# A change to a kernel

A Trainium2 kernel in raw Bass. Each change is traced through the code before it is run; then its result is given, and at the end why.

## The inputs

From the reference program:

~~~python
D_MODEL = 1024
BATCH = 1
SEQ = 256
DEPTH = 2
GRID_W = 64
CTX_LEN = 256
HEAD_DIM = 64
ROPE_THETA = 10000.0
Q_BLOCK = 128
MLA_HEADS = 8
MLA_Q_RANK = 256
MLA_KV_RANK = 128
MLA_NOPE = 64
MLA_ROPE = 32
MLA_V = 64
SWA_HEADS = 8
SWA_KV_HEADS = 2
SWA_GROUP = SWA_HEADS // SWA_KV_HEADS
WINDOW = 128
DIFF_HEADS = D_MODEL // (2 * HEAD_DIM)
D_FF = 2816
ALPHA = (2 * DEPTH) ** 0.25
BETA = (8 * DEPTH) ** -0.25
LN_EPS = 1e-5
RMS_EPS = 1e-6
NEG_INF = -1e30
N_EVEN = (DEPTH + 1) // 2
N_ODD = DEPTH // 2
EVEN_Q_SIZES = (MLA_Q_RANK, SWA_HEADS * HEAD_DIM)
EVEN_KV_SIZES = (MLA_KV_RANK, MLA_ROPE, SWA_KV_HEADS * HEAD_DIM, SWA_KV_HEADS * HEAD_DIM)
EVEN_Q_COLS = sum(EVEN_Q_SIZES)
EVEN_IN = EVEN_Q_COLS + sum(EVEN_KV_SIZES)
EVEN_OUT = MLA_HEADS * MLA_V + SWA_HEADS * HEAD_DIM
DIFF_QK_COLS = DIFF_HEADS * 2 * HEAD_DIM
ODD_IN = 3 * DIFF_QK_COLS
ODD_OUT = DIFF_HEADS * 2 * HEAD_DIM
DEPTH_2 = 1
D_MIX = 2 * D_MODEL
D_SSD = D_MIX // 2
D_SC = D_MIX - D_SSD
CHUNK = 128
def setup_inputs(seed=0):
    out = dict(first_inputs(seed))
    for name, value in second_inputs(seed + 1).items():
        if name != "x":
            out[name + "_2"] = value
    return out
def setup_inputs(seed=0):
    import zlib
    import numpy as np
    out = dict(_drawn_inputs(seed))
    spreads = {}
    factors = {'b_mod': 4.126,
     'ffn_conv_b': 6.977,
     'mla_q_norm': 8.0,
     'mla_w_qb': 3.184,
     'mla_kv_norm': 8.0,
     'swa_sink': 8.0,
     'diff_lam_q1': 3.116,
     'diff_lam_k2': 5.614,
     'diff_subln_g': 35.689,
     'sc_norm_2': 3.288,
     'norm_ffn_2': 2.896,
     'router_group_b_2': 33.216,
     'router_expert_b_2': 3.875,
     'norm_final_2': 22.785}
    for name, (base, spread) in spreads.items():
        noise = np.random.default_rng([zlib.crc32(name.encode()), seed]).standard_normal(out[name].shape)
        drawn = base * np.exp(spread * noise) if base else spread * noise
        out[name] = __import__('jax').numpy.asarray(drawn.astype(out[name].dtype))
    for name, factor in factors.items():
        out[name] = (out[name] * factor).astype(out[name].dtype)
    return out
~~~

## The kernel

This version passes the check below. Parts that the changes do not touch are left out, as marked.

~~~python
import math
from contextlib import ExitStack, nullcontext
import numpy as np
import concourse.bass as bass
from concourse import mybir
F32 = mybir.dt.float32
F32R = mybir.dt.float32r
ALU = mybir.AluOpType
ACT = mybir.ActivationFunctionType
AX = mybir.AxisListType
D = 1024
F = 2816
NF = F // 128
S = 256
NT = 272
# ... lines 16 to 25 left out
NL = 256
NQ = NL // 4
# ... lines 28 to 33 left out
HALF = NF // 2
# ... lines 35 to 38 left out
    at, n = {}, 0
# ... lines 40 to 48 left out
        at[name] = (n, cols)
# ... lines 50 to 52 left out
    at, n = {}, 0
# ... lines 54 to 59 left out
        at[name] = (n, cols)
        n += cols
    return at, n
def rope_table(dim):
    row = np.repeat(np.arange(S // 64), 64).astype(np.float32)
# ... lines 65 to 82 left out
    at, n = const_layout()
# ... lines 84 to 121 left out
    for g, first, steps in MOD_GROUPS[l]:
# ... lines 123 to 125 left out
FIRST_TILES = ((0, 128, "kept.qa", 0), (128, 128, "kept.qa", 1), (256, 128, "kept.kv"), (320, 96, "kept.kr"),
               (416, 128, "kept.ks"), (544, 128, "kept.vs"))
FIRST = 672
def chunk_plan():
# ... lines 130 to 151 left out
    for e in range(NP + 1):
        if e < NP:
            p += [(("eg", x, i), 2048) for i in range(2) for x in (e, partner(e))]
        down = [(("ed", x, i), 2048) for i in range(2) for x in (e - 1, partner(e - 1))] if e else []
        up = [(("eu", x, i), 2048) for i in range(2) for x in (e, partner(e))] if e < NP else []
# ... lines 157 to 179 left out
def host_weights(x):
    keys = [k for k, _ in chunk_plan()]
    first = keys.index(("eg", 0, 0))
# ... lines 183 to 252 left out
    at, n = vec_layout()
# ... lines 254 to 289 left out
        self.engine, self.count = engine, {}
    def up(self, name, *key):
        signal = name.split(".")[0]
        assert self.home.setdefault(signal, self.engine) == self.engine, name
        n = self.count[signal] = self.count.get(signal, 0) + 1
        assert self.value.setdefault((name,) + key, n) == n, (name, key)
        return (self.final[signal] if self.final else None), 1
    def at(self, name, *key):
        if not self.final:
            return None, 1
        return self.final[name.split(".")[0]], self.value[(name,) + key]
class Banks:
    def __init__(self):
        self.of = {}
# ... lines 304 to 307 left out
        self.of[key] = self.order.pop(0)
        return self.of[key], self.freed.get(self.of[key])
    def give(self, bank, *mark):
        self.order.append(bank)
        self.freed[bank] = mark
# ... lines 313 to 322 left out
def build(nc, wts, xin, meta, vecs, conds, csts, gains, out):
# ... lines 324 to 326 left out
    index = {key: n for n, (key, _) in enumerate(plan)}
    with ExitStack() as ctx:
        sb = lambda name, shape: ctx.enter_context(nc.sbuf_tensor(name, shape, F32))
        sem = lambda name: ctx.enter_context(nc.semaphore(name))
        X = sb("X", [128, 8, 512])
        XF = X.rearrange("p a b -> p (a b)")
# ... lines 333 to 358 left out
        fold = sb("fold", [128, 8, 8])
        lnc = sb("lnc", [128, 4, 8])
        small = sb("small", [128, 256])
        MT = sb("MT", [128, 128])
# ... lines 363 to 365 left out
        ps = ctx.enter_context(nc.psum_tensor("ps", [128, 8, 512], F32))
# ... lines 367 to 372 left out
        VEC, CST, META, COND = (s_v, 16), (s_c, 16), (s_pool, 16), (s_cd, 16)
        marks, banks, over_banks, chosen = Marks(), Banks(), Banks(), {}
        up, at = marks.up, marks.at
        def V(name, i=0, n=1):
            return vec[:, vat[name][0] + i:vat[name][0] + i + n]
        def C(name, n=None):
            return cst[:, cat[name][0]:cat[name][0] + (n or cat[name][1])]
        def B(*key):
            return ps[:, banks.of[key], :]
        def bank(e, *key):
            b, freed = banks.take(*key)
            if freed:
                e.wait_ge(*at(*freed))
            return b
        ident = C("ident")
        EPS5, EPS6 = C("eps5"), C("eps6")
# ... lines 389 to 433 left out
        def act_high(e, n, ahead=3):
            for i in range(high_at[0], min(n + ahead, len(plan))):
                high_at[0] = i + 1
                if whole[i]:
                    continue
                e.wait_ge(*landed(i))
                if turn[i] >= SPLITS:
                    e.wait_ge(*at("used", chunk_of_turn[turn[i] - SPLITS]))
                e.activation(split_parts(i)[0], raw(i), ACT.Copy).then_inc(*up("high", i))
# ... lines 443 to 450 left out
                e.tensor_tensor(lo, raw(i), hi.bitcast(F32), ALU.subtract).then_inc(*up("low", i))
# ... lines 452 to 457 left out
        def pe_warm(e, b, n, x):
            for _ in range(n):
                e.matmul(ps[:, b, :], x[:, 0:128], x[:, 0:512], start=True, stop=True)
# ... lines 461 to 607 left out
            e.tensor_scalar(lnc[:, 1, :], V(f"{bname}{lg}", 0, 8), ALPHA, None, ALU.mult).then_inc(*up("fold", tag))
# ... lines 609 to 616 left out
        def pe_sums(e, b, ones, x, q, start, stop):
            for g in range(4):
                t = e.matmul(ps[32 * g:32 * g + 32, b, 0:q], C(ones, 32), x[:, q * g:q * g + q], start=start, stop=stop)
            return t
        def pe_spread(e, b, x, q):
            for g in range(4):
                t = e.matmul(ps[:, b, q * g:q * g + q], ident[:, 32 * g:32 * g + 1].to_broadcast([128, 128]), x,
                             start=True, stop=True)
            return t
# ... lines 626 to 649 left out
        def pe_norm(e, N, between=(), warm=None):
            b = bank(e, "mean", N.tag)
            e.wait_ge(*at("variance.mean", N.tag))
            pe_spread(e, b, N.MU, N.q).then_inc(*up("mean", N.tag))
            banks.give(b, "scaled.centered", N.tag, 7)
            for c in between[:1]:
                pe_mod(e, 1, c)
            b = bank(e, "unit_dev", N.tag)
            if warm is not None:
                weights(e, warm)
                pe_warm(e, b, 3, split_parts(warm)[0])
            e.wait_ge(*at("variance.inverse", N.tag))
            pe_spread(e, b, N.RS, N.q).then_inc(*up("mean.unit_dev", N.tag))
            banks.give(b, "scaled", N.tag, 7)
            for c in between[1:]:
                pe_mod(e, 1, c)
        def act_shift(e, N):
            e.wait_ge(*at("moments.shift_sums", N.tag))
            e.activation(N.SH, B("shift_sums", N.tag)[:, 0:N.q], ACT.Copy).then_inc(*up("shift_row", N.tag))
        def square_at(j):
            return 2 - j % 2 if j else 0
        def act_squares(e, N, j):
            tag = N.tag
            e.wait_ge(*(at("center", tag, j) if j < 3 else at("y", tag, j)))
            if j >= 3:
                e.wait_ge(*at("center.squares", tag, j - 2))
            e.activation(N.SQ[:, square_at(j), :], X[:, j, 0:N.n], ACT.Square).then_inc(*up("square", tag, j))
        def dve_add_moments(e, N, j):
            tag, x = N.tag, X[:, j, 0:N.n]
            e.wait_ge(*(at("center", tag, j) if j < 3 else at("y", tag, j)))
            if j > 1:
                e.wait_ge(*at("center.sums", tag, j - 1))
            e.tensor_tensor(N.SUM, N.SUM if j > 1 else X[:, 0, 0:N.n], x, ALU.add).then_inc(*up("center.sums", tag, j))
            e.wait_ge(*at("square", tag, j))
            if j > 1:
# ... lines 685 to 696 stand in the diff
            H = parts(8, n)
            e.wait_ge(*at("fold", tag))
            for j in range(8):
                hb = N.HB[:, j % 3, :]
                e.wait_ge(*at("scaled", tag, j))
                if j >= 3:
                    e.wait_ge(*at("norm_low", tag, j - 3))
                for s, a, z in halves(n):
                    t = e.activation(hb[:, a:z], N.T8[:, j, a:z], ACT.Identity, scale=fold[:, s, j:j + 1],
                                     bias=fold[:, 2 + s, j:j + 1])
                t.then_inc(*up("input", tag, j))
                e.wait_ge(*at("input", tag, j))
                e.activation(H[0][:, j, :], hb, ACT.Copy).then_inc(*up("norm_high", tag, j))
        def act_residual(e, N, y, j, nx):
            e.activation(y[:, j, 0:nx], N.T8[:, j, 0:nx], ACT.Identity, scale=lnc[:, 0, j:j + 1],
                         bias=lnc[:, 1, j:j + 1]).then_inc(*up("residual", N.tag, j))
        def dve_shift(e, N, before):
            e.wait_ge(*at("moments.shift", N.tag))
            for j in range(8):
# ... lines 716 to 722 stand in the diff
            e.wait_ge(*at("variance.mean", tag))
            e.tensor_tensor(N.RS, N.MU, B("moment", tag, 0)[:, 0:q], ALU.mult).then_inc(*up("variance.square", tag))
            e.wait_ge(*at("moments", tag, 7))
            e.wait_ge(*at("variance.square", tag))
            e.tensor_tensor(N.VR, B("moment", tag, 1)[:, 0:q], N.RS, ALU.subtract).then_inc(*up("variance", tag))
            e.wait_ge(*at("root.dev", tag))
            e.reciprocal(N.RS, N.VR).then_inc(*up("variance.inverse", tag))
            e.wait_ge(*at("mean", tag))
            def center(j):
                if j < 8:
                    e.tensor_tensor(y[:, j, :], y[:, j, :], B("mean", tag)[:, 0:n],
                                    ALU.subtract).then_inc(*up("scaled.centered", tag, j))
            center(0)
            center(1)
            e.wait_ge(*at("mean.unit_dev", tag))
# ... lines 738 to 750 stand in the diff
                    e.wait_ge(*at("scaled.centered", tag, j))
                    e.tensor_tensor(N.T8[:, j, :], y[:, j, :], unit, ALU.mult).then_inc(*up("scaled", tag, j))
                    center(j + 2)
                if j:
                    i = j - 1
                    e.wait_ge(*at("norm_high", tag, i))
                    e.tensor_tensor(H[1][:, i, :], N.HB[:, i % 3, :], H[0][:, i, :].bitcast(F32),
                                    ALU.subtract).then_inc(*up("norm_low", tag, i))
        def pe_out_pair(e, key, src, arrive, n, tag):
            c = index[key + (0,)]
            bs = [bank(e, "out", key, m) for m in range(2)]
            two_tiles(e, c, weights(e, c), [ps[:, b, 0:n] for b in bs], src, key + (0,), True, (arrive,))
            for m in range(2):
                banks.give(bs[m], "y", tag, m)
        def pe_out(e, key, nk, src, arrive, n, mt_per, l, tag, mean=True, pair=False, between=()):
# ... lines 766 to 768 left out
            for i in range(1 if pair else 0, 8 // mt_per):
# ... lines 770 to 772 left out
                for m in range(mt_per):
# ... lines 774 to 780 left out
                    t.then_inc(*(up("used", c) if m == mt_per - 1 else up("tile", *key, j)))
# ... lines 782 to 796 left out
        def act_out_sums(e, N, j):
            if j == 0:
                act_shift(e, N)
            elif j == 2:
                for i in range(3):
                    act_squares(e, N, i)
            elif j > 2:
                act_squares(e, N, j)
# ... lines 805 to 811 stand in the diff
                        act_out_sums(e, NORMS[tag], j)
                        if tag == "n10" and j == 2:
                            act_high(e, c, 4)
                    if i == 8 // mt_per - 2:
                        e.activation(small[:, 127:128], EPS5, ACT.Sqrt)
        def dve_out(e, key, n, mt_per, l, gt, tag, nxt):
            added = 1
            for i in range(8 // mt_per):
                c = index[key + (i,)]
                if tag == "n10":
# ... lines 822 to 831 left out
                for m in range(mt_per):
# ... lines 833 to 836 left out
                    e.wait_ge(*(at("used", c) if m == mt_per - 1 else at("tile", *key, j)))
# ... lines 838 to 841 left out
                    if j > 2 and tag in NORMS:
                        e.wait_ge(*at("center", tag, j))
# ... lines 844 to 858 left out
        def pe_ffn(e, F_):
            l, n = F_.l, F_.n
            H = parts(8, n)
            for half in range(2):
                if half == 0:
                    bs = [(bank(e, "gate", l, f), bank(e, "up", l, f)) for f in range(2)]
                    if l:
                        pe_warm(e, bs[0][0], 2, split_parts(index["gu", l, 0])[0])
                    four_tiles(e, [index["gu", l, f] for f in range(2)], [[ps[:, b, 0:n] for b in bf] for bf in bs], H,
                               [("gu", l, f) for f in range(2)], ("norm_low", F_.arrive), ("norm_high", F_.arrive))
                for i in range(HALF):
                    f = HALF * half + i
                    if f < 2:
                        bg, bu = bs[f]
                    else:
                        c = index["gu", l, f]
                        w = weights(e, c)
                        bg, bu = bank(e, "gate", l, f), bank(e, "up", l, f)
                        two_tiles(e, c, w, (ps[:, bg, 0:n], ps[:, bu, 0:n]), H, ("gu", l, f), False)
                    banks.give(bg, "conv", l, f, 1)
# ... lines 879 to 884 stand in the diff
        def through(l, f):
            return index["gu", l, f + 2] + 1 - index["gu", l, f]
        def act_ffn(e, F_, put_off):
            l, n = F_.l, F_.n
            H2 = ffn_parts(n)
            for half in range(2):
                for i in range(HALF):
                    f = HALF * half + i
# ... lines 893 to 899 left out
                    e.activation(F_.T[:, z, :], B("gate", l, f)[:, 0:n], ACT.Identity, scale=V(f"cw{l}", 22 + f),
                                 bias=V(f"cb{l}", f)).then_inc(*up("middle", l, f))
# ... lines 902 to 908 left out
                    if half and i == 0:
                        e.wait_ge(*at("used", index["down", l, 0, 7]))
# ... lines 911 to 916 left out
        def dve_ffn(e, F_, gt_from, fold_next=None):
# ... lines 918 to 920 left out
            for half in range(2):
                for i in range(HALF):
# ... lines 923 to 939 left out
                    e.tensor_tensor(F_.SG[:, z, :], F_.SG[:, z, :], B("up", l, f)[:, 0:n],
                                    ALU.mult).then_inc(*up("gated", l, f))
# ... lines 942 to 944 left out
                    e.tensor_tensor(H2[1][:, i, :], F_.SG[:, z, :], H2[0][:, i, :].bitcast(F32),
                                    ALU.subtract).then_inc(*up("part_low", l, f))
                    if l and i == HALF - 1:
# ... lines 948 to 953 stand in the diff
                key = ("down", l, half)
                dve_out(e, key, n, 1, l, 40, F_.tag if half else key,
                        ("y", ("down", l, 0)) if half else ("residual", gt_from))
        TMP0 = [None]
        turned_keys = []
        def dve_rope(e, key, dst, rows, cos, sin, TMP, arrive=None, tm=None):
# ... lines 960 to 966 left out
            e.stream_shuffle(out=tm, in_=dst[0:rows, 0:256], mask=[i ^ step for i in range(32)]).then_inc(*up("rope.turn", *key))
            e.wait_ge(*at("rope.turn", *key))
            e.tensor_tensor(tm, tm, C(sin)[0:rows, :], ALU.mult).then_inc(*up("rope.sin", *key))
# ... lines 970 to 973 left out
            e.tensor_tensor(dst[0:rows, 0:256], dst[0:rows, 0:256], tm, ALU.add).then_inc(*up("rope", *key))
# ... lines 975 to 979 left out
        QA, SQ, RS, HT = area(2, 512), area(2, 512), area(512), area(3, 512)
# ... lines 981 to 1005 left out
        N10 = Norm("n10", 256)
        XL = X[:, :, 0:256]
        R = XF[:, 0:8 * NT].rearrange("p (a b) -> p a b", a=8)
        top[0] = 0
# ... lines 1010 to 1017 stand in the diff
            pe_block_mod(e, 0)
            w = weights(e, index["abk", 0])
            bs = [bank(e, *name) for _, _, *name in FIRST_TILES]
            pe_warm(e, bs[0], 2, w[0])
            pe_block_turn(e, 0)
            pe_warm(e, bs[0], 2, w[0])
# ... lines 1024 to 1074 left out
        def act_keep(e, dst, m, name, done, n=512):
# ... lines 1076 to 1097 left out
        def act_first_block(e, j):
# ... lines 1099 to 1102 left out
            e.activation(HT[:, j % 3, 256:512], X[:, j, 256:512], ACT.Identity, scale=modv[0][:, 8 + j, 1:2],
                         bias=modv[0][:, j, 1:2]).then_inc(*up("h_high.ctx", j))
# ... lines 1105 to 1306 left out
        def pe_scores(e, j):
            kind, p, lat, qt = UNITS[j]
            bs = [bank(e, "scores", j, s) for s in range(2)]
# ... lines 1310 to 1353 left out
        def act_scores(e, j):
# ... lines 1355 to 1358 left out
            for s in range(2):
# ... lines 1360 to 1363 left out
                for q in range(query_tiles(j)):
                    t = e.activation(PA3[z][s][:, n * q:n * q + n], B("scores", j, s)[:, n * q:n * q + n], ACT.Exp,
                                     bias=column(nm, j, s, q), scale=sc, accum_out=column(sm, j, s, q))
# ... lines 1367 to 1556 left out
        HEADS = (range(6), range(6, 8))
# ... lines 1558 to 1575 left out
        def pe_spread_weights(e, part):
            e.wait_ge(*at("diff_weighed.head", part))
            for h in HEADS[part]:
                b = bank(e, "spread", h)
                for qt in range(2):
                    t = e.matmul(ps[:, b, 128 * qt:128 * qt + 128], weight[:, qt, h:h + 1].to_broadcast([128, 128]),
                                 ident, start=True, stop=True)
# ... lines 1583 to 1654 left out
                    e.scalar_tensor_tensor(out=Qd[:, h, :], in0=Qd[:, h, :], scalar=sg, in1=B("spread", h)[:, 0:256],
                                           op0=ALU.mult, op1=ALU.mult).then_inc(*up("od_unit", h))
# ... lines 1657 to 1676 left out
        def act_diff_scores(e, j, qts=(0, 1)):
            c0, z = 4 * (j % 3), j % 3
            e.wait_ge(*at("diff_max.shift", j))
            for qt in qts:
                for a in range(2):
# ... lines 1682 to 1684 left out
                    e.activation(P3[z][:, qt, :] if a else PAD[:, z, qt, :], B("diff_scores", j, i), ACT.Exp,
                                 bias=nm[:, c0 + i:c0 + i + 1], scale=0.125,
# ... lines 1687 to 1718 left out
        def pe_head_sum(e, h):
            part = int(h >= HEADS[1][0])
            b = bank(e, "head_sums", part) if h == HEADS[part][0] else banks.of["head_sums", part]
            e.wait_ge(*at("diff_exp.square", h))
# ... lines 1723 to 1728 left out
        def act_diff_values(e, h):
# ... lines 1730 to 1732 left out
            e.activation(SQ1, Qd[:, h, :], ACT.Square).then_inc(*up("diff_exp.square", h))
# ... lines 1734 to 1737 left out
        ZS, XC, YC = area(8, NT), area(16, NT), area(8, NL)
# ... lines 1739 to 1745 left out
        spare = XF[:, 8 * NT:]
        CV = spare[:, 0:816].rearrange("p (a b) -> p a b", a=3)
        CG = spare[:, 816:1360].rearrange("p (a b) -> p a b", a=2)
        YS = XC[:, 8:16, LATENT]
        sc_root = spare[:, 1648:1648 + NT]
# ... lines 1751 to 1785 stand in the diff
        def pe_by_token(e, tag, w, n, arrive, b):
            for k in range(8):
                e.wait_ge(*at("normed", arrive, k))
                t = e.matmul(ps[0:n, b, 0:NT], V(w, n * k, n), UB[:, k, :], start=k == 0, stop=k == 7)
            t.then_inc(*up("tokens", tag))
            banks.give(b, "token.row", tag)
        def pe_token_turn(e, tag, n, row):
            b = bank(e, "tokens.turned", tag)
            e.wait_ge(*at("token.row", tag))
# ... lines 1795 to 1799 left out
        def dve_token_row(e, tag, n, row):
            e.wait_ge(*at("tokens", tag))
            e.wait_ge(*at("normed", "mix", 7))
            e.tensor_copy(row[0:n, :], B("tokens", tag)[0:n, 0:NT]).then_inc(*up("token.row", tag))
# ... lines 1804 to 1809 left out
        def pe_win_tile(e, c, m, name):
# ... lines 1811 to 1813 left out
            for k in range(8):
                t = mm3(e, ps[:, b, z:NT], w, slice(256 * k + 128 * m, 256 * k + 128 * m + 128),
                        at_k(YP, k, slice(z, NT)), k, 8)
            t.then_inc(*(up("used", c) if m else up("tile", *name)))
        def win_done(f):
# ... lines 1819 to 1831 stand in the diff
                c = index["win", i]
                if i > 1:
                    weights(e, c)
                for m in range(2):
                    f = 2 * i + m
                    if i > 1:
                        pe_win_tile(e, c, m, ("win", f))
                    banks.give(banks.of["win", f], *(("gate_z", f) if f < 8 else ("conv_x", f - 8, 2)))
                if i == 1:
                    pe_by_token(e, "dt", "wdt", 16, "mix", bank(e, "tokens", "dt"))
# ... lines 1842 to 1865 stand in the diff
                    act_time(e)
                if i:
                    act_win_tiles(e, (2 * i - 2, 2 * i - 1))
        def act_win_tiles(e, fs):
            for f in fs:
                if f < 8:
                    e.wait_ge(*win_done(f))
                    e.activation(ZS[:, f, LATENT], B("win", f)[:, LATENT], ACT.Silu).then_inc(*up("gate_z", f))
# ... lines 1874 to 1878 left out
        def act_win_tap(e, f):
# ... lines 1880 to 1885 left out
            e.activation(CV[:, z, a:NT], B("win", f)[:, a:NT], ACT.Identity, scale=V("scw", 48 + x),
                         bias=V("scb", x)).then_inc(*up("conv_tap", x))
        def act_win_gate(e, f):
# ... lines 1889 to 1892 left out
            e.activation(XC[:, x, a:NT], CV[:, z, a:NT], ACT.Silu).then_inc(*up("xc", x))
        def dve_win_tile(e, f):
# ... lines 1895 to 1900 left out
            for i, a in enumerate((2, 1, 0)):
# ... lines 1902 to 1904 left out
                e.scalar_tensor_tensor(out=CV[:, z, o + sft:NT], in0=B("win", f)[:, o:NT - sft],
                                       scalar=V("scw", 16 * a + x), in1=CV[:, z, o + sft:NT], op0=ALU.mult,
                                       op1=ALU.add).then_inc(*up("conv_x", x, i))
        def dve_win(e):
            def low(j):
# ... lines 1910 to 1916 stand in the diff
                    dve_time(e)
                for f in (2 * i - 2, 2 * i - 1):
                    if f >= 0:
                        dve_win_tile(e, f)
                if i == 1:
                    dve_token_row(e, "dt", 16, sc_root)
        def act_time(e):
# ... lines 1924 to 1926 left out
            e.activation(dab, dab, ACT.Exp, scale=-1.0).then_inc(*up("time", 1))
            e.activation(aex[:, 0:16], V("alog", 0, 16), ACT.Exp)
            e.wait_ge(*at("time", 1))
            e.activation(dtl, dab, ACT.Ln, bias=1.0, scale=1.0).then_inc(*up("time", 2))
# ... lines 1931 to 1945 left out
        def act_sc_tile(e, f):
            x, part = divmod(f, 3)
            if part == 0:
                e.wait_ge(*win_done(24 + f))
                e.activation(YC[:, x, :], B("win", 24 + f)[:, LATENT], ACT.Copy).then_inc(*up("sc_gate.kept", x))
# ... lines 1951 to 1958 left out
        def dve_sc_tile(e, f):
            x, part = divmod(f, 3)
# ... lines 1961 to 1966 left out
            e.tensor_tensor(CG[:, zz, 14:NT], CG[:, zz, 14:NT], B("win", 24 + f)[:, 14:NT],
                            ALU.mult).then_inc(*up("sc_out", x, 0))
# ... lines 1969 to 1993 left out
        def act_sc_root(e, first, last):
# ... lines 1995 to 1997 left out
            e.activation(sc_quarter, B("sc_sum", first)[:, 0:NQ], ACT.Sqrt, bias=EPS6,
                         scale=1.0).then_inc(*up("root.sc", first))
# ... lines 2000 to 2018 left out
        def dve_sc_norm(e, first, last):
            def low(x):
# ... lines 2021 to 2215 left out
        def pe_second_half(e):
            for i in range(12):
                c = index["win", 12 + i]
                weights(e, c)
                for m in range(2):
                    f = 2 * i + m
                    x, part = divmod(f, 3)
                    pe_win_tile(e, c, m, ("win", 24 + f))
# ... lines 2224 to 2436 left out
        squares, mean_square, rstd = area(2, 3), area(2), area(2)
# ... lines 2438 to 2445 left out
        over_g = deep[:, 2 * SLOT:2 * SLOT + 4 * NL].rearrange("p (a b) -> p a b", a=4)
        over_c = deep[:, 2 * SLOT + 4 * NL:2 * SLOT + 5 * NL]
        over_t = deep[:, 3 * SLOT:4 * SLOT].rearrange("p (c f) -> p c f", c=2)
# ... lines 2449 to 2455 stand in the diff
            return gh.unsqueeze(3).to_broadcast([128, 2, 4, 4])
        def dve_route(e):
            e.memset(masks, 0.0).then_inc(*up("route", "zero"))
            e.wait_ge(*at("gathered_act.square", 1, 2))
            e.tensor_reduce(mean_square, squares, AX.X, ALU.add).then_inc(*up("route.square"))
            e.wait_ge(*at("root.tokens"))
            e.reciprocal(rstd, rstd).then_inc(*up("route.unit"))
            e.wait_ge(*at("route.unit"))
# ... lines 2464 to 2472 left out
            e.tensor_tensor(beats, rows.unsqueeze(3).to_broadcast(whole), rows.unsqueeze(4).to_broadcast(whole),
                            ALU.subtract).then_inc(*up("route", "ahead"))
# ... lines 2475 to 2481 left out
            e.tensor_reduce(beaten, beats, AX.X, ALU.add).then_inc(*up("route", "beaten"))
# ... lines 2483 to 2571 left out
        def pe_gather(e, q):
            bs = [bank(e, "gather", q, j) for j in range(2)]
# ... lines 2574 to 2600 left out
        def act_xg(e, q):
            for j in (0, 2):
                e.wait_ge(*at("gather", q, j))
                for i in range(2):
                    t = e.activation(XG[:, 1 - q % 2, 2 * j + i, :], B("gather", q, j)[:, 256 * i:256 * i + 256], ACT.Copy,
                                     scale=V("nffn", 2 * j + i))
# ... lines 2607 to 2971 left out
                e.tensor_copy(over_c, O("spread", x)[:, 0:NL]).then_inc(*up("over_added.cols", x))
# ... lines 2973 to 3001 left out
        def act_last_norm(e):
# ... lines 3003 to 3010 left out
            for n in range(2):
                e.wait_ge(*at("gathered_dve.gained", n, 1))
                o = LAST_OUT[:, 1, 512 * n:512 * n + 512]
                e.activation(o, o, ACT.Copy, scale=last_rstd[:, 1:2]).then_inc(*up("root.out", n))
# ... lines 3015 to 3018 left out
        def dve_last_norm(e):
# ... lines 3020 to 3022 left out
            for c in range(2):
                e.wait_ge(*at("root.last_square", c, 1))
            e.tensor_tensor(last_rstd, last_squares[:, :, 0], last_squares[:, :, 1], ALU.add).then_inc(*up("gathered_dve.last_sum"))
            dve_gain(e, 1, 1)
            e.wait_ge(*at("root.last"))
            e.reciprocal(last_rstd, last_rstd).then_inc(*up("gathered_dve.last_unit"))
# ... lines 3029 to 3033 left out
        def tensor_program(e):
# ... lines 3035 to 3037 left out
            pe_norm(e, N00, MODS_FIRST)
            pe_ffn(e, F0)
            pe_norm(e, N01, MODS_LAST)
            pe_diff_inputs(e)
            pe_diff(e)
            pe_out(e, ("dout",), 8, OD, "od_low", 256, 2, 1, "n10", pair=True,
# ... lines 3044 to 3050 stand in the diff
            pe_routing(e)
            pe_experts(e)
        def scalar_program(e):
# ... lines 3054 to 3057 left out
            act_norm(e, N00, X)
            act_ffn(e, F0, [lambda j=j: act_residual(e, N00, X, j, 512) for j in range(8)])
            act_norm(e, N01, X)
# ... lines 3061 to 3074 left out
        def vector_program(e):
# ... lines 3076 to 3079 left out
            dve_norm(e, N00, X)
            dve_ffn(e, F0, "n00", ("n01", 1, 8, 0, "ln2g", "ln2b", 0))
            dve_norm(e, N01, X)
            dve_mod(e, 1, MODS_LAST[-1])
            dve_mod_end(e)
            dve_diff_inputs(e)
            dve_diff(e)
            dve_fold(e, "n10", 1, 32, 24, "ln1g", "ln1b", 1)
            dve_out(e, ("dout",), 256, 2, 1, 16, "n10", ("residual", "n01"))
# ... lines 3089 to 3095 stand in the diff
            dve_routing(e)
            dve_experts(e)
            dve_last_norm(e)
        offs = np.cumsum([0] + [128 * c for _, c in plan])
        whole_free = {("kvb", 0): ("key_tile", 2), ("qb", 0): ("query_tile", 3), ("qb", 1): ("query_tile", 7),
                      ("kvb", 1): ("key_tile", 6)}
        def slot_free(m):
# ... lines 3103 to 3105 left out
            return at(*whole_free[key]) if whole[m] else at("low", m)
# ... lines 3107 to 3193 left out
        for engine, program in (("PE", tensor_program), ("ACT", scalar_program), ("DVE", vector_program),
                                ("SP", sync_program), ("POOL", pool_program)):
# ... lines 3196 to 3212 left out
            run("PE", tensor_program, e)
# ... lines 3214 to 3238 left out
~~~

## The check

Each version is built for the chip and then run in the instruction-level simulator with its race detector on. The run must end, and the outputs must be finite and agree with the reference within bounds. A version can fail by a data race, a semaphore race, a deadlock, NaN or inf, wrong values, a read of memory that it has not written, or a refusal by the build. The simulator fills memory that was never written with NaN and refuses most reads of bytes that still belong to an earlier tile. The race detector takes semaphore waits and drains, with what follows from them, as order. Queue order serves between TensorE's matmuls and transposes, except in the row-tile case below; on another engine it does not order a compute instruction's write after an earlier compute instruction's read, whatever the distance. It also counts as data races, when nothing orders them, two engines on one PSUM bank and 32-partition quadrant, reads included; two matmuls from different row tiles of one tiling mode into one bank and quadrant; and two Pool instructions in which different Q7 cores both read or both write the same 16 partitions, the cores being counted from each operand's start partition. A wait on an engine's compute instruction covers its earlier compute instructions. Most reads of SBUF or PSUM bytes last written under another tensor's name are refused, padding included.

## Change 1, to the kernel above

~~~diff
--- before.py
+++ after.py
@@ -685,12 +685,80 @@
                 e.wait_ge(*at("center.squares", tag, j - 1))
             e.tensor_tensor(N.SQ[:, 0, :], N.SQ[:, 0, :], N.SQ[:, square_at(j), :],
                             ALU.add).then_inc(*up("center.squares", tag, j))
+            if tag == "n11":
+                dve_add_linear(e, N, j)
+        def dve_joint_sums(e):
+            g, b = V("ln2g1", 0, 8), V("ln2b1", 0, 8)
+            e.wait_ge(*META)
+            e.wait_ge(*at("input", "n10", 7))
+            e.wait_ge(*at("norm_low", "n10", 7))
+            e.scalar_tensor_tensor(out=GB2, in0=g, scalar=2.0, in1=b, op0=ALU.mult, op1=ALU.mult)
+            e.tensor_tensor(fold[:, 1, :], b, b, ALU.mult)
+            e.tensor_tensor(MT_SQUARES, MT[:, :], MT[:, :], ALU.mult).then_inc(*up("fold.squares"))
+            e.wait_ge(*at("fold.squares"))
+            e.tensor_reduce(fold[:, 2, 0:1], GB2, AX.X, ALU.add)
+            e.tensor_reduce(fold[:, 2, 1:2], fold[:, 1, :], AX.X, ALU.add)
+            e.tensor_reduce(META_SUM, MT_SQUARES.rearrange("p (j t) -> p t j", j=8), AX.X, ALU.add).then_inc(*up("fold.sums"))
+        def pe_joint_sums(e):
+            b = bank(e, "joint")
+            e.wait_ge(*at("fold.sums"))
+            e.matmul(ps[:, b, 0:2], C("o1024"), fold[:, 2, 0:2], start=True, stop=True)
+            e.matmul(ps[:, b, 2:18], C("o1024"), META_SUM, start=True, stop=True).then_inc(*up("moments.joint"))
+            banks.give(b, "fold.joint")
+        def dve_joint_copy(e):
+            e.wait_ge(*at("moments.joint"))
+            e.tensor_scalar(LINEAR_MEAN, B("joint")[:, 0:1], -1.0, None, ALU.mult)
+            e.tensor_scalar(SHIFT_MEAN, B("joint")[:, 1:2], 1e-6, None, ALU.add)
+            e.tensor_copy(META_ROOT, B("joint")[:, 2:18]).then_inc(*up("fold.joint"))
+        def dve_add_linear(e, N, j):
+            if j == 1:
+                e.tensor_scalar(LINEAR, X[:, 0, 0:N.n], GB2[:, 0:1], None, ALU.mult).then_inc(*up("center.linear", N.tag, 0))
+            e.wait_ge(*at("center.linear", N.tag, j - 1))
+            e.wait_ge(*(at("center", N.tag, j) if j < 3 else at("y", N.tag, j)))
+            e.scalar_tensor_tensor(out=LINEAR, in0=X[:, j, 0:N.n], scalar=GB2[:, j:j + 1], in1=LINEAR, op0=ALU.mult,
+                                   op1=ALU.add).then_inc(*up("center.linear", N.tag, j))
+        def pe_joint_norm(e, N, warm):
+            tag = N.tag
+            b = bank(e, "mean", tag)
+            e.wait_ge(*at("variance.mean", tag))
+            pe_spread(e, b, N.MU, N.q).then_inc(*up("mean", tag))
+            banks.give(b, "scaled.centered", tag, 7)
+            s = bank(e, "stat", "mix")
+            e.wait_ge(*at("center.linear", tag, 7))
+            for g in range(4):
+                t = e.matmul(ps[32 * g:32 * g + 32, s, NQ:2 * NQ], C("o1024", 32), LINEAR[:, NQ * g:NQ * g + NQ], start=True,
+                             stop=True)
+            t.then_inc(*up("stat.linear"))
+            b = bank(e, "unit_dev", tag)
+            e.wait_ge(*at("variance.inverse", tag))
+            pe_spread(e, b, N.RS, N.q).then_inc(*up("mean.unit_dev", tag))
+            banks.give(b, "scaled", tag, 7)
+        def dve_joint_norm(e, N, y):
+            tag, n, q = N.tag, N.n, N.q
+            e.wait_ge(*at("moments.first", tag, 7))
+            e.tensor_copy(N.MU, B("moment", tag, 0)[:, 0:q]).then_inc(*up("variance.mean", tag))
+            e.wait_ge(*at("variance.mean", tag))
+            e.tensor_tensor(N.RS, N.MU, B("moment", tag, 0)[:, 0:q], ALU.mult).then_inc(*up("variance.square", tag))
+            dve_add_linear(e, N, 7)
+            e.wait_ge(*at("moments", tag, 7))
+            e.wait_ge(*at("variance.square", tag))
+            e.tensor_tensor(N.VR, B("moment", tag, 1)[:, 0:q], N.RS, ALU.subtract).then_inc(*up("variance", tag))
+            e.wait_ge(*at("root.dev", tag))
+            e.reciprocal(N.RS, N.VR).then_inc(*up("variance.inverse", tag))
+            e.wait_ge(*at("mean", tag))
+            for j in range(8):
+                e.tensor_tensor(y[:, j, :], y[:, j, :], B("mean", tag)[:, 0:n],
+                                ALU.subtract).then_inc(*up("scaled.centered", tag, j))
+        def dve_scaled(e, N, y, j):
+            e.wait_ge(*at("scaled.centered", N.tag, j))
+            e.scalar_tensor_tensor(out=N.T8[:, j, :], in0=y[:, j, :], scalar=V("ln2g1", j),
+                                   in1=B("unit_dev", N.tag)[:, 0:N.n], op0=ALU.mult, op1=ALU.mult).then_inc(*up("scaled", N.tag, j))
         def act_norm(e, N, y, full=True):
             tag, n = N.tag, N.n
             e.wait_ge(*at("variance", tag))
             e.activation(N.VR, N.VR, ACT.Sqrt, bias=EPS5, scale=1.0).then_inc(*up("root.dev", tag))
             if tag in ROOT_FIRST:
-                c = index[("dout", 3) if tag == "n10" else ("down", 1, 1, 7)]
+                c = index["dout", 3]
                 act_high(e, c, next_pair(c))
             if not full:
                 return
@@ -716,7 +784,7 @@
                 e.wait_ge(*(at(*before, j) if j > 2 else at("y", N.tag, j)))
                 e.tensor_tensor(X[:, j, 0:N.n], X[:, j, 0:N.n], B("shift", N.tag)[:, 0:N.n],
                                 ALU.subtract).then_inc(*up("center", N.tag, j))
-        def dve_norm(e, N, y, full=True):
+        def dve_norm(e, N, y):
             tag, n, q = N.tag, N.n, N.q
             e.wait_ge(*at("moments.first", tag, 7))
             e.tensor_copy(N.MU, B("moment", tag, 0)[:, 0:q]).then_inc(*up("variance.mean", tag))
@@ -738,13 +806,6 @@
             unit = B("unit_dev", tag)[:, 0:n]
             if tag == "n01":
                 e.wait_ge(*at("used", index["mod", 1, MODS_LAST[0]]))
-            if not full:
-                for j in range(8):
-                    e.wait_ge(*at("scaled.centered", tag, j))
-                    e.scalar_tensor_tensor(out=N.T8[:, j, :], in0=y[:, j, :], scalar=V("ln2g1", j), in1=unit, op0=ALU.mult,
-                                           op1=ALU.mult).then_inc(*up("scaled", tag, j))
-                    center(j + 2)
-                return
             H = parts(8, n)
             for j in range(9):
                 if j < 8:
@@ -805,7 +866,9 @@
         def act_out(e, key, mt_per, tag=None):
             for i in range(8 // mt_per):
                 c = index[key + (i,)]
-                if i < 8 // mt_per - 1 or tag not in ROOT_FIRST:
+                if tag == "n11" and i == 6:
+                    act_high(e, c, index["win", 1] + 1 - c)
+                elif i < 8 // mt_per - 1 or tag not in ROOT_FIRST:
                     act_high(e, c, next_pair(c) if tag and i == 8 // mt_per - 1 else 3)
                 if tag:
                     for j in range(i * mt_per, i * mt_per + mt_per):
@@ -879,6 +942,8 @@
                     banks.give(bu, "gated", l, f)
                     if l == 0 and f in MOD_AT:
                         pe_mod(e, 1, MOD_AT[f])
+                    if l and f == HALF + 4:
+                        pe_joint_sums(e)
                 pe_mod_end(e)
                 pe_out(e, ("down", l, half), HALF, ffn_parts(n), lambda k: ("part_low", l, HALF * half + k), n, 1, l, F_.tag,
                        half == 1)
@@ -948,6 +1013,10 @@
                         dve_low(e, c, 3)
                     if l == 0 and f in MOD_AT:
                         dve_mod(e, 1, MOD_AT[f])
+                    if l and f == HALF + 2:
+                        dve_joint_sums(e)
+                    if l and f == HALF + 6:
+                        dve_joint_copy(e)
                 dve_mod_end(e)
                 if half and fold_next:
                     dve_fold(e, *fold_next)
@@ -1010,8 +1079,11 @@
         F1 = Ffn(1, 256, "n10", "n11")
         top[0] = ARENA - 16 * 256
         N11 = Norm("n11", 256)
+        GB2, LINEAR_MEAN, SHIFT_MEAN = fold[:, 0, :], fold[:, 3, 0:1], fold[:, 3, 1:2]
+        LINEAR, MT_SQUARES = N11.HB[:, 0, :], N11.HB[:, 1, 0:128]
+        META_SUM, META_ROOT, META_UNIT = (N11.HB[:, 2, 16 * i:16 * i + 16] for i in range(3))
         NORMS = {N.tag: N for N in (N00, N01, N10, N11)}
-        ROOT_FIRST = ("n10", "n11")
+        ROOT_FIRST = ("n10",)
         PAIR_AHEAD = {"n00": (2, 3), "n01": (6, 7), "n10": (2,), "n11": (6,)}
         def pe_inputs(e):
             e.wait_ge(*at("cond"))
@@ -1751,35 +1823,57 @@
         sd_root = ZS[:, 7, 0:NQ]
         sc_quarter = sc_root[:, 0:NQ]
         UB = XD.rearrange("p a b -> p (a b)")[:, 0:8 * NT].rearrange("p (a b) -> p a b", a=8)
-        def pe_stat(e, tag, j, sq, warm, x):
-            e.wait_ge(*at("stat_square_act", tag, j))
-            t = pe_sums(e, banks.of["stat", tag], "o1024", sq[:, j, :], NT // 4, j == 0, j == 7)
-            if j == 7:
-                t.then_inc(*up("stat", tag))
-                banks.give(banks.of["stat", tag], "root.stat", tag)
-                pe_warm(e, warm, 5, x)
-                pe_stat_spread(e, tag)
-        def pe_stat_spread(e, tag):
-            b = bank(e, "stat_spread", tag)
-            e.wait_ge(*at("normed.inverse", tag))
-            pe_spread(e, b, STAT_ROWS[tag], NT // 4).then_inc(*up("stat.spread", tag))
-            banks.give(b, "normed", tag, 7)
-        def act_stat_root(e, tag):
-            e.wait_ge(*at("stat", tag))
-            e.activation(STAT_ROWS[tag], B("stat", tag)[:, 0:NT // 4], ACT.Sqrt, bias=EPS6,
-                         scale=1.0).then_inc(*up("root.stat", tag))
-        def dve_stat_norm(e, tag, gname, dst, then):
-            row = STAT_ROWS[tag]
-            e.wait_ge(*at("root.stat", tag))
-            e.reciprocal(row, row).then_inc(*up("normed.inverse", tag))
+        def pe_stat(e, warm, x):
+            s = banks.of["stat", "mix"]
+            for j in range(8):
+                e.wait_ge(*at("stat_square_act", "mix", j))
+                t = pe_sums(e, s, "o1024", ZS[:, j, 16:NT], NQ, j == 0, j == 7)
+            t.then_inc(*up("stat", "mix"))
+            banks.give(s, "normed.mean_square")
+            pe_warm(e, warm, 5, x)
+            b = bank(e, "stat_spread")
+            e.wait_ge(*at("normed.inverse"))
+            e.matmul(ps[:, b, 0:16], ident[:, 0:1].to_broadcast([128, 128]), META_UNIT, start=True, stop=True)
+            for g in range(4):
+                t = e.matmul(ps[:, b, 16 + NQ * g:16 + NQ * g + NQ], ident[:, 32 * g:32 * g + 1].to_broadcast([128, 128]), N11.VR,
+                             start=True, stop=True)
+            t.then_inc(*up("stat.spread"))
+            banks.give(b, "normed", "mix", 7)
+        def dve_stat_norm(e, dst, then):
+            rs, row, linear = N11.RS, N11.VR, N11.SH
+            e.wait_ge(*at("variance.inverse", "n11"))
+            e.tensor_tensor(row, rs, rs, ALU.mult).then_inc(*up("normed.square"))
+            e.wait_ge(*at("stat.linear"))
+            e.scalar_tensor_tensor(out=linear, in0=N11.MU, scalar=LINEAR_MEAN, in1=B("stat", "mix")[:, NQ:2 * NQ], op0=ALU.mult,
+                                   op1=ALU.add).then_inc(*up("normed.linear", 0))
+            e.wait_ge(*at("normed.linear", 0))
+            e.tensor_tensor(linear, linear, rs, ALU.mult).then_inc(*up("normed.linear", 1))
+            e.wait_ge(*at("root.meta"))
+            e.reciprocal(META_UNIT, META_ROOT)
+            e.wait_ge(*at("mean.unit_dev", "n11"))
+            dve_scaled(e, N11, XL, 0)
+            e.wait_ge(*at("stat", "mix"))
+            e.wait_ge(*at("normed.square"))
+            e.wait_ge(*at("normed.linear", 1))
+            e.tensor_tensor(row, B("stat", "mix")[:, 0:NQ], row, ALU.mult).then_inc(*up("normed.part"))
+            e.wait_ge(*at("normed.part"))
+            e.tensor_tensor(row, row, linear, ALU.add).then_inc(*up("normed.mean_square"))
+            for j in (1, 2):
+                dve_scaled(e, N11, XL, j)
+            e.wait_ge(*at("root.stat"))
+            e.reciprocal(row, row).then_inc(*up("normed.inverse"))
+            for j in (3, 4, 5):
+                dve_scaled(e, N11, XL, j)
             e.wait_ge(*at("joined"))
-            e.wait_ge(*at("stat.spread", tag))
+            e.wait_ge(*at("stat.spread"))
             for j in range(8):
                 e.wait_ge(*at("residual", "n11", j))
-                e.scalar_tensor_tensor(out=dst[:, j, :], in0=R[:, j, :], scalar=V(gname, j),
-                                       in1=B("stat_spread", tag)[:, 0:NT], op0=ALU.mult,
-                                       op1=ALU.mult).then_inc(*up("normed", tag, j))
-                if j > 1:
+                e.scalar_tensor_tensor(out=dst[:, j, :], in0=R[:, j, :], scalar=V("nmix", j),
+                                       in1=B("stat_spread")[:, 0:NT], op0=ALU.mult,
+                                       op1=ALU.mult).then_inc(*up("normed", "mix", j))
+                if j < 2:
+                    dve_scaled(e, N11, XL, j + 6)
+                else:
                     then(j - 2)
             then(6)
             then(7)
@@ -1819,13 +1913,10 @@
             c = index["win", f // 2]
             return at("used", c) if f % 2 else at("tile", "win", f)
         def pe_win(e):
-            bank(e, "stat", "mix")
             bs = [[bank(e, "win", 2 * i + m) for m in range(2)] for i in range(2)]
             w = split_parts(index["win", 0])[0]
+            pe_stat(e, bs[0][0], w)
             pe_warm(e, bs[0][0], 4, w)
-            for j in range(8):
-                pe_stat(e, "mix", j, ZS, bs[0][0], w)
-                pe_warm(e, bs[0][0], 1 if j < 7 else 5, w)
             four_tiles(e, [index["win", i] for i in range(2)], [[ps[:, b, 0:NT] for b in bi] for bi in bs], YP,
                        [("win", 0), ("win", 2)], ("u_low",), ("u_high",))
             for i in range(12):
@@ -1842,24 +1933,30 @@
                 if i == 2:
                     pe_token_turn(e, "dt", 16, sc_root)
         def act_joined(e, j):
+            e.wait_ge(*at("scaled", "n11", j))
             e.activation(R[:, j, 16:NT], N11.T8[:, j, :], ACT.Identity, bias=V("ln2b1", j),
                          scale=1.0).then_inc(*up("residual", "n11", j))
         def act_win(e):
+            e.wait_ge(*at("fold.joint"))
+            e.activation(META_ROOT, META_ROOT, ACT.Sqrt, bias=EPS6, scale=1.0).then_inc(*up("root.meta"))
+            for j in range(8):
+                e.wait_ge(*at("scaled.centered", "n11", j))
+                e.activation(ZS[:, j, 16:NT], XL[:, j, :], ACT.Square,
+                             scale=V("ln2g1", j)).then_inc(*up("stat_square_act", "mix", j))
+            act_joined(e, 0)
+            e.wait_ge(*at("normed.mean_square"))
+            e.activation(N11.VR, N11.VR, ACT.Sqrt, bias=SHIFT_MEAN, scale=1.0).then_inc(*up("root.stat"))
+            for j in range(1, 4):
+                act_joined(e, j)
             e.wait_ge(*META)
-            e.activation(ZS[:, :, 0:16], MT.rearrange("p (a b) -> p a b", a=8), ACT.Square)
-            for j in range(8):
-                e.wait_ge(*at("scaled", "n11", j))
-                e.activation(ZS[:, j, 16:NT], N11.T8[:, j, :], ACT.Square, bias=V("ln2b1", j),
-                             scale=1.0).then_inc(*up("stat_square_act", "mix", j))
-            for j in range(2):
-                act_joined(e, j)
-            act_stat_root(e, "mix")
             e.activation(R[:, :, 0:16], MT.rearrange("p (a b) -> p a b", a=8), ACT.Copy).then_inc(*up("joined"))
-            for j in range(2, 8):
+            for j in range(4, 6):
                 act_joined(e, j)
             for j in range(8):
                 e.wait_ge(*at("normed", "mix", j))
                 e.activation(YP[0][:, j, :], UB[:, j, :], ACT.Copy).then_inc(*up("u_high", j))
+                if j < 2:
+                    act_joined(e, j + 6)
             for i in range(12):
                 act_high(e, index["win", i])
                 if i == 3:
@@ -1910,7 +2007,7 @@
                 e.wait_ge(*at("u_high", j))
                 e.tensor_tensor(YP[1][:, j, :], UB[:, j, :], YP[0][:, j, :].bitcast(F32),
                                 ALU.subtract).then_inc(*up("u_low", j))
-            dve_stat_norm(e, "mix", "nmix", UB, low)
+            dve_stat_norm(e, UB, low)
             for i in range(12):
                 dve_low(e, index["win", i])
                 if i == 3:
@@ -2449,7 +2546,6 @@
         over_u = deep[:, 4 * SLOT:5 * SLOT].rearrange("p (k t) -> p k t", k=8)
         def over(a, n=4):
             return a.unsqueeze(2).to_broadcast([128, 2, n])
-        STAT_ROWS = {"mix": sc_root[:, 0:NT // 4]}
         def by_group(x):
             return x.rearrange("p c (g e) -> p c g e", g=4)
         def chosen_group():
@@ -3044,7 +3140,7 @@
                    between=MODS_LATE[:1])
             pe_norm(e, N10, MODS_LATE[1:])
             pe_ffn(e, F1)
-            pe_norm(e, N11, (), index["win", 0])
+            pe_joint_norm(e, N11, index["win", 0])
             pe_win(e)
             pe_second_half(e)
             pe_wout(e)
@@ -3089,7 +3185,7 @@
             dve_norm(e, N10, XL)
             dve_mod(e, 1, MODS_LATE[-1])
             dve_ffn(e, F1, "n10")
-            dve_norm(e, N11, XL, False)
+            dve_joint_norm(e, N11, XL)
             dve_win(e)
             dve_second_half(e)
             dve_wout(e)
~~~

### Trace

1. Hunks in order.
- New `dve_joint_sums`, `pe_joint_sums`, `dve_joint_copy`, `dve_add_linear`, `pe_joint_norm`, `dve_joint_norm`, `dve_scaled`: `fold` rows 0 to 3, `N11.HB`, banks "joint", "mean", "stat", "unit_dev", signals fold, moments, center, stat.
- `act_norm`: the look-ahead key becomes `("dout", 3)` only.
- `dve_norm` loses its `full=False` branch.
- `act_out`: for n11 at i = 6, `act_high` reaches through `("win", 1)`.
- `pe_ffn` calls `pe_joint_sums` at f = 15; `dve_ffn` calls sums at f = 13 and copy at f = 17.
- New aliases in `fold` and `N11.HB`; n11 leaves `ROOT_FIRST`.
- `pe_stat` and `dve_stat_norm` rewritten: bank "stat" columns 0:64 and 64:128, `N11.VR`, `SH`, `RS`.
- `pe_win`, `act_joined`, `act_win`, `dve_win` reordered; `STAT_ROWS` removed; both programs call the joint norm.

2. `fold` reuse. ACT reads `fold[:, s, j]` in `act_norm` for n10. `dve_joint_sums` waits `input n10 7` before overwriting rows 0 and 1, which covers every earlier ACT read. The two first writes precede the instruction that raises `fold.squares`, and that wait covers them before the reduces. `fold.sums` sits on the last reduce and orders the PE reads of `fold[:, 2, 0:2]` and `META_SUM`. `GB2` is written before `fold.squares`, which DVE itself waits, so the later pointer-scalar reads are ordered.

3. Bank "joint". PE writes columns 0:2 and 2:18 with start on both; the second start clears bits, not data, so both results stand. `dve_joint_copy` waits `moments.joint`, and the bank returns under `fold.joint`. PE at f = 15 needs DVE past f = 13, DVE at f = 17 needs PE past f = 15: no cycle. Whether `N11.HB` overlaps live FFN buffers at f = 13 depends on lines left out.

4. `LINEAR` chain. Is the call run once per j? The printed context shows `if tag == "n11": dve_add_linear(e, N, j)` inside `dve_add_moments`, and `dve_joint_norm` also calls it with j = 7. If `dve_add_moments` ran for j = 7, `up("center.linear", "n11", 7)` would be raised twice with different counts and the assert in `Marks.up` would stop the build. The callers are left out. The names `moments.first tag 7` and `moments tag 7` are raised in unprinted PE code, so the range of j is not settled here. Each trip waits `center.linear j-1`; j = 7 waits `y n11 7`. The later in-place centering of `X[:, 7]` follows `root.dev`, not `center.linear 7` directly.

5. That last point as a question: is the read of `X[:, 7]` by `dve_add_linear(7)` ordered before the DVE write `y[:, 7] -= mean`? The linear op precedes the op raising `variance`. ACT waits `variance`, raises `root.dev`, DVE waits it. A wait on a DVE instruction covers earlier DVE ones, so the chain closes it.

6. Bank "stat", linear part. `pe_joint_norm` writes columns 64:128 per quadrant g = 0..3 and raises `stat.linear`. DVE waits `stat.linear`, then reads `B("stat","mix")[:, NQ:2*NQ]` on all 128 partitions and raises `normed.linear 0`.

7. Same bank, squares part. `pe_stat` trip j = 0 waits only `stat_square_act mix 0`, then `pe_sums` writes `ps[32g:32g+32, s, 0:64]` for all four quadrants. The Trainium skill, PSUM — Partial Sum Buffer, states that two engines on one bank and quadrant collide even at disjoint columns, and the check counts that as a race. Is the DVE read of step 6 ordered before this PE write?
- PE's waits since the linear matmuls: a freed mark for "unit_dev", `variance.inverse`, four freed marks for the "win" banks, `stat_square_act 0`.
- `stat_square_act j` follows `scaled.centered n11 j`, raised at the end of `dve_joint_norm`, which precedes `dve_stat_norm` on DVE. ACT's other wait, `fold.joint`, is older still.
- `variance.inverse` also precedes `dve_stat_norm`.
- The freed marks remain. `take` pops the oldest free bank. "mean" is given back under `scaled.centered n11 7`, "unit_dev" under `scaled n11 7`. The first precedes the linear read on DVE. The second follows it.

8. Could a "win" bank carry `scaled n11 7`? `scaled 7` is raised inside the `normed` loop at j = 1, after `stat.spread`, which PE raises at the end of `pe_stat`. A wait on it before `pe_stat` would be a deadlock. Count: eight banks; "stat" is held; "unit_dev" goes to the back of the order. Seven are free if nothing else is held, four win takes use the oldest four, "stat_spread" takes the fifth. "unit_dev" is seventh, so it is not reached. Two further held banks would still leave it to "stat_spread" only at three held; the printed lines show none, "moment" and "shift" releases being left out. So no freed mark later than `normed.linear 0` gates `pe_stat`, and any that did would have to come from `dve_stat_norm`; the only such marks are `scaled n11 7`, `normed.mean_square` and `normed mix 7`.

9. The reverse order: does the DVE read come after all eight PE trips? DVE waits `stat mix` only later, after `dve_scaled(0)`. The read of columns 64:128 comes before that wait. So the DVE read and the PE writes of trips 0..7 have no semaphore between them in either direction: a bank and quadrant conflict on every schedule for the detector.

10. Remaining places.
- `row = N11.VR` rewritten by `rs*rs`: the wait `variance.inverse` covers the reciprocal that read it.
- `N11.SH` as `linear`: earlier PE reads precede `mean`, which DVE waited.
- `META_UNIT`: the reciprocal has no mark, but `normed.inverse` is later on DVE and PE waits it. `META_ROOT` already holds a mean of squares; the root adds `EPS6`.
- Bank "mean": DVE only. Bank "unit_dev": `mean.unit_dev` is waited before `dve_scaled(0)`.
- `R` aliases `XF[:, 0:2176]`, that is X rows 0 to 4. `act_joined(j)` writes flat 272j+16 to 272j+272; X row k live part is 512k to 512k+256. j = 1 writes 288:544 into row 1, needs `scaled 1`: waited. j = 3 writes 832:1088, row 2: `scaled 3` covers. j = 7 writes 1920:2176, row 4: covered. The head copy `R[:, :, 0:16]` touches 544 (row 1), 1088 (row 2), 1632 (row 3), 1904 (row 3 dead part); it follows `act_joined(3)`, whose wait covers `scaled 3`. ACT's own Square reads of XL are covered through `stat mix` and `normed.mean_square` for j ≥ 1; `act_joined(0)` writes X row 0 after ACT's Square read of row 0 with only `scaled 0` waited. `scaled 0` follows `root.meta` and `mean.unit_dev`, neither after `stat_square_act 0`. That is an unordered write after read on ACT, a second race.
- Arithmetic: mean of (g·y·rs + b)² = rs²·mean(g²y²) + rs·(mean(2gb·x) − mu·mean(2gb)) + mean(b²), matching the code.

11. Weighing. The PE write against the DVE read on bank "stat" is unordered on every schedule and comes first; the ACT write after read on X row 0 follows and is of the same kind. A builder assert from step 4 is possible but rests on unseen lines. The forecast is a data race.

Verdict before the run: it fails with a data race (chance of passing: 7 in 100).

### Result

The version failed with a data race.

~~~text
PsumBankConflict: PSUM bank conflict (core 0): PE WRITE(ps) and the earlier DVE READ(ps) both use PSUM bank 4, partitions 0-31, and nothing orders them: the earlier instruction is DVE instruction #1039 and engine PE is only synchronized with DVE instructions through #1030.
Prior Instruction I-5664 : DVE TensorScalarPtr wait:S[stat]>=1 out=[dt.float32@arena_set+16544:[[16800, 128], [1, 64]]] in=[dt.float32@arena_set+16608:[[16800, 128], [1, 64]], dt.float32@fold_set+24:[[64, 128], [1, 1]], dt.float32@ps_set+2112:[[4096, 128], [1, 64]]] op0=AluOpType.mult reverse0=False op1=AluOpType.add reverse1=False apply_transpose=False is_tensor_scalar_addr=False is_scalar_tensor_tensor=True is_tensor_tensor_scan=False negate_second_output=False  update:S[normed]++1
Current Instruction I-13786 :  PE Matmult wait:S[stat_square_act]>=1 out=[dt.float32@ps_set+2048:[[4096, 32], [1, 64]]] in=[dt.float32@arena_set+16:[[16800, 128], [1, 64]], dt.float32@cst_set+1536:[[2675, 128], [1, 32]]] start_tensor_calc=True stop_tensor_calc=False tile_size=(128, 32) tile_position=(0, 0) 
~~~

## Trying a fix

Steps 7 and 9 found it: DVE #1039 is their linear read of "stat", I-13786 the first squares matmul, and PE knows DVE only through #1030. PE needs `normed.linear 0`. The missing ACT order on X row 0, step 10, is mended too.

~~~diff
--- before.py
+++ after.py
@@ -1826,4 +1826,5 @@
         def pe_stat(e, warm, x):
             s = banks.of["stat", "mix"]
+            e.wait_ge(*at("normed.linear", 0))
             for j in range(8):
                 e.wait_ge(*at("stat_square_act", "mix", j))
@@ -1944,4 +1945,5 @@
                 e.activation(ZS[:, j, 16:NT], XL[:, j, :], ACT.Square,
                              scale=V("ln2g1", j)).then_inc(*up("stat_square_act", "mix", j))
+            e.wait_ge(*at("stat_square_act", "mix", 0))
             act_joined(e, 0)
             e.wait_ge(*at("normed.mean_square"))
~~~

The first wait puts every squares matmul after the DVE read. That read needs only `stat.linear` and `variance.inverse`, neither of which rests on `pe_stat`, so no cycle arises. The second wait names an ACT Square already issued and orders its read before the write to row 0. Neither adds a count or space. The risk is a later fault behind left-out lines, such as an overlap of `YP` with `N11.T8`; a pass is likelier than not. Chance of passing: 77 in 100.

The patched version passed the check.

The run confirms that the build and race check accept both waits; it was not made on a chip. The patch cures the fault: the first wait puts the squares after the read they collided with. It gives up the overlap of those matmuls with DVE's linear step, and no part of the change. The second wait closes step 10's race, which no run had reported, so its need rests on the code.

## Why change 1 failed

The rule comes from the check and from the Trainium skill, PSUM — Partial Sum Buffer: two engines on one bank and quadrant need a semaphore order even at disjoint columns. On a chip an overlap raises `PSUM_COLLISION` and corrupts reads, so the fault is real, though timing-dependent (not run). In the original kernel ACT alone read this bank, after waiting for `stat`, which PE raised on its last matmul there.

The trace in hindsight. The forecast was right. Steps 7 and 9 decided it, and step 10's second race holds on printed code. One list in step 10 is incomplete: the head copy "touches 544 (row 1), 1088 (row 2), 1632 (row 3), 1904". The starts are 272j: 544, 1088 and 1632 fall in live columns, and 1904 is dead as stated, but 0 (row 0, live) was omitted, as were the dead starts 272, 816 and 1360. The wait for `scaled 3` covers row 0 too, so the conclusion stands. Step 8's count of free banks rested on left-out releases; the message confirms that no later mark gated PE. Step 4's assert doubt and step 3's overlap doubt rested on left-out lines; the build succeeded, and the patched version keeps both places unchanged and passes.

To carry over. When a change packs a second result into spare columns of a PSUM bank, list every engine's access to that bank and find a semaphore chain between each pair from different engines that share a quadrant. Disjoint columns in one bank and quadrant give no protection.
